# A change to a kernel

A Trainium2 kernel in raw Bass. Each change is traced through the code before it is run; then its result is given, and at the end why.

## The inputs

From the reference program:

~~~python
D_MODEL = 1024
BATCH = 1
SEQ = 256
DEPTH = 2
GRID_W = 64
CTX_LEN = 256
QBLK = 128
ROPE_THETA = 10000.0
EPS = 1e-6
NEG = -1e30
DH = 64
N_BRANCH = 4
BR_WIDTH = 8 * DH
H_A = 8
Q_LORA = 256
KV_LORA = 128
NOPE_A = 64
ROPE_A = 32
V_A = 64
H_B = 8
KV_B = 2
WINDOW = 128
H_C = 8
KH_MAX = 8
KW = 16
H_D = 8
KV_D = 2
D_FF = 256 * (-(-8 * D_MODEL // (3 * 256)))
MOD_CHUNKS = 6
IN_SPLITS = (
    ('a_cq', Q_LORA), ('a_ckv', KV_LORA), ('a_kr', ROPE_A),
    ('b_q', H_B * DH), ('b_k', KV_B * DH), ('b_v', KV_B * DH),
    ('c_q', H_C * DH), ('c_k', H_C * DH), ('c_v', H_C * DH),
    ('d_q', H_D * DH), ('d_k', KV_D * DH), ('d_v', KV_D * DH),
    ('gate', N_BRANCH * D_MODEL),
)
IN_COLS = sum(w for _, w in IN_SPLITS)
kernel_name = 'hybrid_gated_mixer_dit'
_drawn_inputs = setup_inputs
def setup_inputs(seed: int = 0) -> dict:
    key = jax.random.key(seed)
    ks = jax.random.split(key, 23)
    f32 = jnp.float32
    def nrm(k, shape, std):
        return jax.random.normal(k, shape, f32) * std
    def gain(k, n):
        return 1.0 + 0.05 * jax.random.normal(k, (DEPTH, n), f32)
    L = DEPTH
    return {
        'x': nrm(ks[0], (BATCH, SEQ, D_MODEL), 1.0),
        'c': nrm(ks[1], (BATCH, D_MODEL), 1.0),
        'ctx': nrm(ks[2], (BATCH, CTX_LEN, D_MODEL), 1.0),
        'c_ctx': nrm(ks[3], (D_MODEL,), 1.0),
        'w_mod': nrm(ks[4], (L, D_MODEL, MOD_CHUNKS * D_MODEL), 0.5 * D_MODEL ** -0.5),
        'b_mod': nrm(ks[5], (L, MOD_CHUNKS * D_MODEL), 0.02),
        'g_pre_mix': gain(ks[6], D_MODEL),
        'g_post_mix': gain(ks[7], D_MODEL),
        'g_pre_ffn': gain(ks[8], D_MODEL),
        'g_post_ffn': gain(ks[9], D_MODEL),
        'w_in': nrm(ks[10], (L, D_MODEL, IN_COLS), D_MODEL ** -0.5),
        'g_a_q': gain(ks[11], Q_LORA),
        'g_a_kv': gain(ks[12], KV_LORA),
        'w_a_uq': nrm(ks[13], (L, Q_LORA, H_A * (NOPE_A + ROPE_A)), Q_LORA ** -0.5),
        'w_a_ukv': nrm(ks[14], (L, KV_LORA, H_A * (NOPE_A + V_A)), KV_LORA ** -0.5),
        'sink_b': nrm(ks[15], (L, H_B), 0.5),
        'rpb_c': nrm(ks[16], (L, H_C, 2 * KH_MAX - 1, 2 * KW - 1), 0.2),
        'g_d_q': gain(ks[17], DH),
        'g_d_k': gain(ks[18], DH),
        'w_branch': nrm(ks[19], (L, N_BRANCH, BR_WIDTH, D_MODEL), BR_WIDTH ** -0.5),
        'w_out': nrm(ks[20], (L, D_MODEL, D_MODEL), D_MODEL ** -0.5),
        'w_ffn_in': nrm(ks[21], (L, D_MODEL, 2 * D_FF), D_MODEL ** -0.5),
        'w_ffn_out': nrm(ks[22], (L, D_FF, D_MODEL), D_FF ** -0.5),
    }
def setup_inputs(seed=0):
    import zlib
    import numpy as np
    out = dict(_drawn_inputs(seed))
    spreads = {}
    factors = {'g_pre_mix': 3.043,
     'g_post_ffn': 2.845,
     'g_a_q': 8.0,
     'g_a_kv': 4.893,
     'sink_b': 64.0,
     'rpb_c': 6.678,
     'g_d_q': 8.0,
     'g_d_k': 8.0}
    for name, (base, spread) in spreads.items():
        noise = np.random.default_rng([zlib.crc32(name.encode()), seed]).standard_normal(out[name].shape)
        drawn = base * np.exp(spread * noise) if base else spread * noise
        out[name] = jnp.asarray(drawn.astype(out[name].dtype))
    for name, factor in factors.items():
        out[name] = (out[name] * factor).astype(out[name].dtype)
    return out
~~~

## The kernel

This version passes the check below. Parts that the changes do not touch are left out, as marked.

~~~python
from contextlib import ExitStack
import math
import numpy as np
import concourse.bass as bass
from concourse import mybir
ALU = mybir.AluOpType
ACT = mybir.ActivationFunctionType
F32 = mybir.dt.float32
F32R = mybir.dt.float32r
AX_X = mybir.AxisListType.X
P = 128
DEPTH, D, SEQ, CTX, DFF, DH = 2, 1024, 256, 256, 2816, 64
NTOK = SEQ + CTX
KT = D // P
# ... lines 15 to 18 left out
QL, KVL, NOPE, ROPE = 256, 128, 64, 32
DA = NOPE + ROPE
# ... lines 21 to 38 left out
SET_PLACES = {('A', 5): (0, 0, 0, 0, .34), ('A', 7): (0, 0, 0, 0, .34, .5, .5), ('B', 7): (0, .1, .2, .35, .35, .6, .7),
              ('B', 20): (-.3, -.3, -.3, -.3, -.3, 0, 0, 0, 0, 0, 0, .34, .34, .4, .4, .4, .67, .67, .67, .67),
# ... lines 41 to 54 left out
for _n, _w in (('ident', 128), ('ones', 1), ('power', 8), ('rotB', 128), ('cosB', 256), ('sinB', 256),
# ... lines 56 to 69 left out
FARENA = 4096
RINGS = {'acc': 3, 'raw': 3, 'rawk': 1, 'tmp': 2, 'fil': 2, 'gate0': 14, 'gate': 8, 'gate2': 8, 'Q': 2, 'K': 2, 'V': 2, 'S': 2, 'P': 2, 'Pn': 2, 'T': 1,
         'PT': 2, 'pv': 1, 'w': W_RING, 'load': L_RING, 'merge': 1, 'spare': 1, 'b3': 1, 'b4': 1, 'bias': 2, 'tab': 2, 'small': 2, 'mod': 2, 'mod1': 4, 'modf': 1}
SIGNALS = {
    'pe': {
        'cin': ('c_turned',), 'par': ('par_turned',), 'xin': ('xin_turned',), 'mod0': ('mod0_pe',), 'mod0sum': (),
# ... lines 76 to 82 stand in the diff
        'un0': ('x_normed',), 'ysq': ('ysq_done',), 'hsq': ('hsq_done',), 'rowput': (), 'rowget': (), 'apA': ('ap_full', 'ap_hi'),
        'evac': ('raw_ready',), 'evacsq': ('rawsq_ready',), 'qks': ('op_hi',), 'vs': ('v_hi',), 'vas': ('va_hi',), 'tab': (), 'bias': ('bias_hi',),
        'ex': ('exp_done',), 'exB': ('exp_done',), 'sinkex': ('sink_done',), 'trs': ('pt_hi',), 'ov': ('o_hi',), 'gsig': ('gate_tanh',),
        'ms': ('m_hi',), 'fsig': ('ffn_sig',), 'fh': ('hid_hi',)},
    'dve': {
        'cin': ('c_silu', 'c_done'), 'mod0': ('mod0_dve',), 'xevd': ('xin_right',), 'mod0add': ('mod0_shift', 'mod0_scale'),
# ... lines 89 to 100 stand in the diff
          'dve': {'stat': 'widen', 'modadd': 'modbias', 'rope': 'ropeadd', 'ropeA': 'ropeaddA', 'mxB': 'sinkmin', 'ov': 'ovadd'}}
LATER = {
    'act': {'qks': 1, 'ysq': -0.5, 'gsig': -1, 'ms': 3.5, 'evac': -0.5},
    'dve': {'un_b': 0.5, 'gmul': -1, 'ystat': -0.5, 'bias': -3.5, 'split': 0.5, 'qks': 0.5, 'ovadd': 0.5, 'ms': 3.5,
        'rope': -0.5, 'vs': 0.5},
    'pool': {'rope': -2, 'gacc': 3},
    'pe': {'bcast': 0.5, 'sc': 2, 'vtr': 0.5},
# ... lines 108 to 170 left out
class Plan:
    def __init__(self):
        self.steps, self.tile = [], {}
        self.slot, self.freed, self.users = {}, {}, {r: [] for r in RINGS}
# ... lines 175 to 179 left out
    def step(self, kind, key, **facts):
        self.steps.append((kind, key, facts))
        self.made.update((name, key) for engine in SIGNALS for name in raised(engine, kind))
# ... lines 183 to 185 left out
    def take(self, ring, key, *frees):
        users = self.users[ring]
        n = RINGS[ring]
        self.slot[ring, key] = len(users) % n
        self.freed[ring, key] = users[-n] if len(users) >= n else ()
        users.append(frees)
    def gemm(self, key, pieces, src, kt_of, rows, n, frees, need=(), ring='acc'):
        self.take(ring, key, *frees)
# ... lines 194 to 198 left out
    def columns(self, kind, key, f):
        if kind in ('mm', 'mm_a', 'mm_b'):
# ... lines 201 to 204 left out
        if kind in ('gmm', 'gmm_a', 'gmm_b'):
            at = f['side'] * SEQ
            return sum(3 * ((SEQ if f['both'] and kind != 'gmm' else n) - at + 32) for *_, n in self.tile[key[0]]['members'] if at < n)
        if kind in ('ym', 'ym_a', 'ym_b'):
            return 3 * (HALF + 32) * len(f['tts'])
        if kind in ('tr', 'bcast', 'xin', 'vtr'):
# ... lines 211 to 213 left out
        if kind in ('sc', 'va_a', 'va_b'):
            return 3 * 544
        if kind == 'sc2':
            u, _, side, _ = key
            return 3 * 544 + 900 + ((4 * 288 if u[1] == 'C' else 320) if side == 'x' and u[1] in 'BC' else 0)
        if kind == 'pv':
            return 2 * (4 if key[2] == 'x' else 2) * 288
        if kind == 'modsum':
# ... lines 222 to 228 stand in the diff
        begin, seconds, later = self.clock[self.settled], SECOND.get(engine, {}), LATER[engine]
        out = []
        for i, (kind, key, f) in enumerate(self.steps):
            if kind == 'split' and (engine, key in self.on_pool) in (('dve', True), ('pool', False)):
                continue
            for part in (kind, seconds.get(kind)):
# ... lines 235 to 245 left out
def win_pieces(l, name, c0, cols=P, halves=None):
    starts = [OFF[name] + h * DH for h in halves] if halves else [OFF[name] + c0]
    return [dict(w='w_in', l=l, row=4 * j, nk=4, cols=cols, starts=starts) for j in range(2)]
def build_plan():
    p = Plan()
    S = p.steps
    def norm_stat(nm, srcs, nh, dim, n, frees):
        p.take('acc', ('stat', nm), ('stat_mean', nm))
        p.step('stat', nm, srcs=srcs, nh=nh, dim=dim, n=n)
        p.take('acc', ('bc', nm), *frees)
        p.step('bcast', nm, n=n)
    def group(key, members, pieces, of):
        p.tile[key] = dict(pieces=pieces, members=members, of=of)
        for k, ring, frees, c0, cols, n in members:
            p.take(ring, k, *frees)
            p.tile[k] = dict(group=key, ring=ring, rows=cols, n=n)
    def normed(key, l, which, side, cols, bank=None):
        p.take('fil', ('ap', key), ('ap_lo', key))
# ... lines 264 to 294 left out
    def begin(nm, l, which, first, nts, hooks):
        both = nts > 2
# ... lines 297 to 311 left out
        def low(i):
# ... lines 313 to 324 left out
        for i, (kind, side, kt) in enumerate(parts):
# ... lines 326 to 365 left out
    for l in range(DEPTH):
# ... lines 367 to 375 left out
        if l == 0:
            for kt in range(KT + 1):
                if kt < KT and kt != 4:
                    normed((nm, 0, kt), 0, 0, None, NTOK)
                if kt:
                    p.step('apB', (nm, 0, kt - 1), side=None, cols=NTOK)
# ... lines 382 to 384 left out
                    if kt == 4:
                        first_columns(1)
                        normed((nm, 0, kt), 0, 0, None, NTOK)
# ... lines 388 to 391 left out
        def proj(name, key, n, c0=0, cols=P, halves=None, frees=(), need=None):
            return p.gemm(key, win_pieces(l, name, c0, cols, halves), 'U', lambda j: range(4 * j, 4 * j + 4), cols, n,
                          frees, need or {})
        units = [('A', h, [h]) for h in range(8)] + [('B', j, [j, j + 4]) for j in range(4)] \
# ... lines 396 to 412 left out
        def pieces_then(make, cost, count=2):
            steps = []
            def first():
                steps.extend(halved(make()))
                S.append(steps.pop(0))
            return [(cost / 2, first)] + [(cost / 2, lambda: S.append(steps.pop(0)))] * (2 * count - 1)
        def chain(key, kind, n, make, ring, gen, free, rows=P, g=None):
            out = pieces_then(make, piece_cost(n, 2), 1) if kind == 'A' else pieces_then(make, piece_cost(n))
# ... lines 421 to 426 stand in the diff
            def stat():
                p.take('acc', ('stat', key), ('stat_mean', key))
                p.step('stat', key, srcs=[key], nh=2, dim=DH, n=n)
            def gain():
                p.take('acc', ('bc', key), ('normed', key))
                p.step('bcast', key, n=n)
                p.step('gn', key, bc=key, n=n, g=g)
# ... lines 434 to 439 stand in the diff
                p.take('tmp', ('rope', key), ('roped', key))
                p.step('rope', key)
            def store():
                p.take(ring, gen, free)
                p.step('qks', key, src='acc' if kind == 'C' else 'raw', rows=(0, rows), n=n, dst=(ring, gen))
            if kind != 'C':
                out.append((0, evac))
            if kind == 'D':
                out += [(2 * n, stat), (4 * n, gain)]
            if kind != 'C':
                out.append((0 if kind == 'A' else TURN, rotate))
            return out + [(0, store)]
        def v_chain(key, gen, free, make):
            out = []
            def evac():
                p.take('raw', key, ('v_turned', key))
                p.step('evac', key, rows=(0, P), n=NTOK)
            def turn():
                p.take('acc', ('vtr', key), ('v_lo', key))
                p.step('vtr', key)
# ... lines 460 to 464 left out
        def projection(u):
            _, b, j = u
            gen = kgen[u]
            qfree = ('scores', last_item[u])
            kfree = ('scores', last_item['K', gen])
            vfree = ('pv_done', last_item['K', gen][:3])
            if b == 'A':
                key, qkey = (l, 'A', 'k', j // 2), (l, 'A', 'q', j)
# ... lines 473 to 475 left out
                def kstore(h):
                    own = (l, 'A', h)
                    p.take('K', own, ('scores', last_item['K', own]))
                    p.step('qks', (l, 'A', 'kh', h), src='acc', of=key, rows=(h % 2 * DH, h % 2 * DH + NOPE), n=NTOK, dst=('K', own))
                qs = chain(qkey, 'A', nq, lambda: p.gemm(
                    qkey, [dict(w='uq', l=l, h=j)], 'cq', lambda _: range(2), DR, nq, [('roped', qkey)],
                    {0: [('op_lo', cq[1]), ('op_lo', cq[0])]}), 'Q', u, qfree, rows=DA)
                return qs if j % 2 else [*qs, (piece_cost(NTOK, 1), both), (0, lambda: kstore(j)), (0, lambda: kstore(j + 1))]
            low = b.lower()
            halves = [j, j + 4] if b in 'BD' else None
# ... lines 486 to 496 stand in the diff
            if b == 'C':
                return vs[:5] + ks + qs + vs[5:]
            if b == 'B':
                return ks[:5] + qs[:4] + [ks[5], qs[4], qs[5], ks[6], qs[6]] + vs
            k_raw, k_sum, k_norm, k_rot, k_store = ks[4:]
            q_raw, q_sum, q_norm, q_rot, q_store = qs[4:]
            v_raw, v_turn, v_store = vs[4:]
            return ks[:4] + [k_raw, *qs[:2], k_sum, *qs[2:4], q_raw, k_norm, q_sum, q_norm, k_rot, k_store, q_rot, q_store] \
                + vs[:4] + [v_raw, v_turn, v_store]
        def bias_steps(u, i):
            if i == 0:
                p.take('bias', u, ('scores', last_item[u]))
# ... lines 509 to 512 left out
        def emit(item_no):
# ... lines 514 to 522 left out
            if k < len(items):
                it = items[k]
                if it[0][1] == 'A':
                    p.take('S', it, ('exp_done', it))
                    p.step('sc', it)
                elif it[1] == first_head[it[0]]:
# ... lines 529 to 531 left out
                    p.step('sc2', it, other=other)
                    p.step('second', other)
# ... lines 534 to 536 left out
                p.step('mxB' if it[0][1] == 'B' else 'mx', it)
        def exponent(k):
            p.step('exB' if items[k][0][1] == 'B' else 'ex', items[k])
# ... lines 540 to 871 left out
        ks = [(l, f) for f in range(2)]
# ... lines 873 to 908 left out
    use = []
    for kind, key, _ in S:
        if kind in ('mm', 'mm_a', 'gmm', 'gmm_a', 'ym', 'ym_a', 'va_a') and key not in p.used:
            p.used.add(key)
            use.append(key)
    for key in use:
# ... lines 915 to 921 left out
    order, done, begun, used = [], 0, set(), set()
# ... lines 923 to 938 left out
    for kind, key, f in order:
# ... lines 940 to 945 left out
        for i, key in enumerate(keys):
# ... lines 947 to 955 left out
def build(nc, x, c, ctx, c_ctx, w_mod, b_mod, g_pre_mix, g_post_mix, g_pre_ffn, g_post_ffn, w_in, g_a_q, g_a_kv,
          w_a_uq, w_a_ukv, sink_b, bias_rows, g_d_q, g_d_k, w_branch, w_out, w_ffn_in, w_ffn_out, consts, out):
    plan = build_plan()
    tile = plan.tile
    weights = dict(w_in=w_in, w_mod=w_mod, w_branch=w_branch, w_out=w_out, w_ffn_in=w_ffn_in, w_ffn_out=w_ffn_out)
    count, total = {}, {}
    queue = {engine: plan.queue(engine) for engine in SIGNALS}
    for engine in SIGNALS:
        for kind, key, _ in queue[engine]:
# ... lines 965 to 970 left out
    for what, key in plan.loads:
# ... lines 972 to 982 left out
    with ExitStack() as es:
        def sb(name, shape, dt=F32):
            return es.enter_context(nc.sbuf_tensor(name, shape, dt))
        sem = {name: es.enter_context(nc.semaphore(name)) for name in total}
        load_sem = [es.enter_context(nc.semaphore(f"load{k}")) for k in range(L_RING)]
# ... lines 988 to 1021 left out
        tmp = sb("tmp", [P, 2, NTOK])
# ... lines 1023 to 1034 left out
        sc = sb("sc", [P, 2, KT])
# ... lines 1036 to 1039 left out
        stat = sb("stat", [P, 6, 8])
# ... lines 1041 to 1044 left out
        bank = [es.enter_context(nc.psum_tensor(f"bank{i}", [P, 512], F32)) for i in range(8)]
        def const(name, rows_=P):
            return C[0:rows_, CONST[name][0]:CONST[name][1]]
# ... lines 1048 to 1059 left out
        def y_wait(eng, nmo, dh, tt):
            g = tile['y', nmo, dh]
            key, end = ('y', nmo, dh), len(g['pieces']) - 1
            if tt == g['nts'] - 1:
                eng.wait_ge(sem['piece_used'], count['piece_used', (key, end)])
# ... lines 1065 to 1068 left out
        def acc(key):
            if ('spare', key) in plan.slot:
                return bank[5]
            return bank[6] if ('merge', key) in plan.slot else bank[plan.slot['acc', key]]
# ... lines 1073 to 1083 left out
        def raw(key):
            if ('rawk', key) in plan.slot:
                return Y[:, BT_AT:BT_AT + NTOK]
            at = RAW_AT + plan.slot['raw', key] * NTOK
            return Y[:, at:at + NTOK]
# ... lines 1089 to 1131 left out
        def last_piece(key):
            of = tile[key].get('group', key)
            return of, len(tile[of]['pieces']) - 1
# ... lines 1135 to 1142 left out
        def split_places(eng, key, f):
# ... lines 1144 to 1146 left out
            if f['src'] == 'acc':
                of = f.get('of', key)
                eng.wait_ge(sem['piece_used'], count['piece_used', last_piece(of)])
# ... lines 1150 to 1167 left out
        def v_ready(eng, l, tt):
            if tt == NTOK // P - 1:
                eng.wait_ge(sem['piece_used'], count['piece_used', (('va', l), 0)])
# ... lines 1171 to 1200 left out
        def _(sp):
# ... lines 1202 to 1223 left out
            for at, (what, key) in enumerate(plan.loads):
# ... lines 1225 to 1250 left out
                done = load_sem[plan.slot['load', key]]
                l = pc['l']
                if pc['w'] == 'uq':
                    h = pc['h']
                    head = dst.rearrange("p (k m) -> p k m", k=2)
                    sp.dma_start(head[:, :, 0:DA], w_a_uq[l, :, h * DA:(h + 1) * DA].rearrange("(k p) m -> p k m", p=P)).then_inc(done, 16)
                    for i, c0 in enumerate(SWAP):
                        at = h * DA + NOPE + c0
                        sp.dma_start(head[:, :, DA + 8 * i:DA + 8 * (i + 1)],
                                     w_a_uq[l, :, at:at + 8].rearrange("(k p) m -> p k m", p=P)).then_inc(done, 16)
                elif pc['w'] == 'ukv':
                    h0, h1 = pc['heads']
                    sp.dma_start(dst.rearrange("p (h m) -> p h m", m=DH),
                                 w_a_ukv[l].rearrange("p (h m) -> p h m", m=P)[:, h0:h1, pc['at']:pc['at'] + DH]).then_inc(done, 16)
                else:
                    w = weights[pc['w']][l, pc['b']] if 'b' in pc else weights[pc['w']][l]
                    r0 = pc['row'] * P
                    if pc.get('b') == 2:
                        c0 = pc['starts'][0]
                        by_head = w[:, c0:c0 + P].rearrange("(r t p) m -> r p t m", r=2, p=DH)
                        for r in range(2):
                            sp.dma_start(dst[r * DH:(r + 1) * DH, :].rearrange("p (t m) -> p t m", t=4), by_head[r]).then_inc(done, 16)
                        continue
                    if 'swap' in pc:
                        n = pc['cols'] - ROPE
                        sp.dma_start(dst[:, 0:n], w[r0:r0 + P, 0:n]).then_inc(done, 16)
                        for i, c0 in enumerate(SWAP):
                            at = pc['swap'] + c0
                            sp.dma_start(dst[:, n + 8 * i:n + 8 * (i + 1)], w[r0:r0 + P, at:at + 8]).then_inc(done, 16)
                        continue
                    m = pc['cols'] // len(pc['starts'])
                    for i, c0 in enumerate(pc['starts']):
                        sp.dma_start(dst.rearrange("p (k m) -> p k m", k=pc['nk'])[:, :, i * m:(i + 1) * m],
                                     w[r0:r0 + pc['nk'] * P, c0:c0 + m].rearrange("(k p) m -> p k m", p=P))\
                            .then_inc(done, 16)
# ... lines 1286 to 1292 left out
        def _(pool):
            for kind, key, f in queue['pool']:
                if kind in ('stat', 'mstat'):
                    m = f['n'] // P * f['nh']
                    pool.wait_ge(sem['stat_mean'], count['stat_mean', key])
                    if count['stat_rstd', key] > 1 and ('stat_wide', key) in count:
                        pool.wait_ge(sem['stat_wide'], count['stat_wide', key] - 1)
                    if count['stat_rstd', key] == 1:
                        pool.wait_ge(s_first, 16)
                    pool.tensor_tensor(stat[:, 1, 0:m], stat[:, 0, 0:m], const('power')[:, 0:m],
                                       ALU.pow).then_inc(sem['stat_rstd'], 1)
                elif kind in ('ystat', 'hstat'):
                    a, tt = kind[0], key[1]
                    at = 0 if a == 'y' else 3
                    pool.wait_ge(sem[a + '_mean'], count[a + '_mean', key])
                    pool.tensor_tensor(row_stat[:, at + 2, tt:tt + 1], row_stat[:, at + 1, tt:tt + 1],
                                       const('power')[:, 0:1], ALU.pow).then_inc(sem[a + '_rstd'], 1)
# ... lines 1310 to 1315 stand in the diff
                                       ALU.mult).then_inc(sem['rope_cos'], 1)
                elif kind == 'bias':
                    u, i = key
                    pool.wait_ge(sem['bias_full'], count['bias_full', key])
                    pool.wait_ge(sem['bias_hi'], count['bias_hi', key])
                    pool.tensor_tensor(bias_r(u, i, 1), Y[:, BT_AT:BT_AT + 384], bias_r(u, i, 0).bitcast(F32),
                                       ALU.subtract).then_inc(sem['bias_lo'], 1)
                elif kind == 'den':
# ... lines 1324 to 1328 left out
                    pool.tensor_tensor(prob('Pn', key).rearrange("p (m k) -> p m k", m=m),
                                       prob('P', key).rearrange("p (m k) -> p m k", m=m),
                                       small[:, plan.slot['small', key], 10:10 + m].unsqueeze(2).to_broadcast([P, m, w]),
                                       ALU.mult).then_inc(sem['prob_ready'], 1)
# ... lines 1333 to 1341 left out
                elif kind == 'gacc':
# ... lines 1343 to 1349 left out
                    pool.tensor_tensor(a, a, fil[:, plan.slot['fil', ('gate', key)], 0:f['n']],
                                       ALU.add).then_inc(sem['gate_acc'], 1)
# ... lines 1352 to 1359 left out
        def _(act):
            for kind, key, f in queue['act']:
# ... lines 1362 to 1383 left out
                elif kind == 'xsq':
# ... lines 1385 to 1387 left out
                    act.activation(fil[:, :, :].rearrange("p a b -> p (a b)"), H[:, key, :], ACT.Square,
                                   accum_out=stat[:, 5, key:key + 1]).then_inc(sem['x_squares'], 1)
                elif kind == 'un0':
                    act.wait_ge(sem['stat_rstd'], count['stat_rstd', (0, 'pre_mix')])
                    act.activation(Y[:, key * D:(key + 1) * D], H[:, key, :], ACT.Copy,
                                   scale=stat[:, 1, key:key + 1]).then_inc(sem['x_normed'], 1)
# ... lines 1394 to 1422 left out
                elif kind == 'apA':
# ... lines 1424 to 1436 left out
                    else:
                        done = 'xin_right' if kt % 2 else 'xin_left'
                        act.wait_ge(sem[done], count[done, kt])
# ... lines 1440 to 1447 left out
                elif kind in ('evac', 'evacsq'):
                    r0, r1 = f['rows']
                    n = f['n']
                    act.wait_ge(sem['piece_used'], count['piece_used', last_piece(key)])
                    src = acc(key)[r0:r1, 0:n]
                    if kind == 'evac':
                        for name, k_ in plan.freed.get(('raw', key), ()):
                            act.wait_ge(sem[name], count[name, k_])
                        act.activation(raw(key)[r0:r1, 0:n], src, ACT.Copy).then_inc(sem['raw_ready'], 1)
# ... lines 1457 to 1465 left out
                elif kind == 'vs':
                    act.wait_ge(sem['v_turned'], count['v_turned', key])
# ... lines 1468 to 1517 left out
                elif kind == 'ov':
                    act.wait_ge(sem['pv_done'], count['pv_done', key[-1]])
                    u = key[0][0]
                    if u[1:] in (('C', 0), ('D', 0)):
                        done = ('up', (u[0], KT - 1, 'CD'.index(u[1])))
                        act.wait_ge(sem['piece_used'], count['piece_used', (done, 0)])
                    hi, _, main, _ = o_places(key)
                    act.activation(hi, main, ACT.Copy).then_inc(sem['o_hi'], 1)
                elif kind == 'gsig':
                    n = f['n']
                    act.wait_ge(sem['piece_used'], count['piece_used', last_piece(('gate', key))])
# ... lines 1529 to 1538 left out
                elif kind == 'fsig':
                    n = f['n']
                    act.wait_ge(sem['piece_used'], count['piece_used', last_piece(('fa', key))])
# ... lines 1542 to 1551 left out
        def _(dve):
            for kind, key, f in queue['dve']:
# ... lines 1554 to 1577 left out
                elif kind == 'mod0add':
                    dve.wait_ge(sem['par_done'], count['par_done', 0])
                    dve.wait_ge(sem['mod0_sum'], count['mod0_sum', key])
                    for part, name in ((1, 'mod0_scale'), (0, 'mod0_shift')):
                        c0 = KT * part + 4 * key
                        dve.tensor_tensor(mod[:, 0, c0:c0 + 4, :],
                                          mod0_bank[:, 2 * c0:2 * c0 + 8].rearrange("p (c s) -> p c s", s=2),
                                          par[:, 0, c0:c0 + 4].unsqueeze(2).to_broadcast([P, 4, 2]),
                                          ALU.add).then_inc(sem[name], 1)
                elif kind == 'coef0':
# ... lines 1588 to 1590 left out
                    dve.scalar_tensor_tensor(out=coef[:, 0, 0, k0:k0 + 4, :], in0=mod[:, 0, KT + k0:KT + k0 + 4, :], scalar=1.0,
                                             in1=par[:, 0, 48 + k0:52 + k0].unsqueeze(2).to_broadcast([P, 4, 2]),
                                             op0=ALU.add, op1=ALU.mult).then_inc(sem['coef0_ready'], 1)
# ... lines 1594 to 1629 left out
                elif kind == 'modadd':
# ... lines 1631 to 1634 left out
                    dve.tensor_reduce(mod[:, l, c0:c1, 0:ns], sums[:, 0:(c1 - c0) * ns * P].rearrange("p (c s k) -> p c s k", s=ns, k=P),
                                      AX_X, ALU.add).then_inc(sem['mod_total'], 1)
                elif kind == 'modbias':
# ... lines 1638 to 1641 left out
                    dve.tensor_tensor(mod[:, l, c0:c1, 0:ns], mod[:, l, c0:c1, 0:ns],
                                      par[:, l, c0:c1].unsqueeze(2).to_broadcast([P, c1 - c0, ns]),
                                      ALU.add).then_inc(sem['mod_ready'], 1)
# ... lines 1645 to 1659 left out
                elif kind in ('stat', 'mstat'):
# ... lines 1661 to 1665 left out
                        dve.wait_ge(sem[f['after'][0]], count[f['after']])
                        sums = stat[:, 5, :]
                    if count['stat_mean', key] > 1:
                        dve.wait_ge(sem['stat_rstd'], count['stat_rstd', key] - 1)
                    dve.tensor_scalar(stat[:, 0, 0:m], sums[:, 0:m], 1.0 / f['dim'], EPS, ALU.mult,
                                      ALU.add).then_inc(sem['stat_mean'], 1)
                elif kind == 'widen':
                    m, w = f['n'] // P * f['nh'], P // f['nh']
                    dve.wait_ge(sem['stat_rstd'], count['stat_rstd', key])
                    if count['rstd_bcast', key] > 1:
                        dve.wait_ge(sem['rstd_bcast'], count['rstd_bcast', key] - 1)
                    dve.tensor_copy(wide[:, 0:f['n']].rearrange("p (m w) -> p m w", w=w),
                                    stat[:, 1, 0:m].unsqueeze(2).to_broadcast([P, m, w])).then_inc(sem['stat_wide'], 1)
# ... lines 1679 to 1687 left out
                elif kind == 'ysum':
                    nmo, tt = key
                    dve.wait_ge(sem['ysq_done'], count['ysq_done', (nmo, 0, tt)])
                    dve.tensor_scalar(row_stat[:, 0, tt:tt + 1], y_sums[:, 0, tt:tt + 1], 1.0 / D, EPS, ALU.mult,
                                      ALU.add).then_inc(sem['y_first'], 1)
                elif kind == 'ystat':
# ... lines 1694 to 1696 left out
                    dve.scalar_tensor_tensor(out=row_stat[:, 1, tt:tt + 1], in0=y_sums[:, 1, tt:tt + 1], scalar=1.0 / D,
                                             in1=row_stat[:, 0, tt:tt + 1], op0=ALU.mult,
                                             op1=ALU.add).then_inc(sem['y_mean'], 1)
                elif kind == 'hn':
                    nmo, tt, dh = key
                    dve.wait_ge(sem['y_rstd'], count['y_rstd', (nmo, tt)])
# ... lines 1703 to 1705 left out
                    dve.scalar_tensor_tensor(out=htok(tt, dh), in0=ytok(tt, dh), scalar=row_stat[:, 2, tt:tt + 1],
                                             in1=htok(tt, dh), op0=ALU.mult, op1=ALU.add).then_inc(sem['h_new'], 1)
                elif kind == 'hsum':
                    nmo, tt = key
                    dve.wait_ge(sem['hsq_done'], count['hsq_done', (nmo, tt, 0)])
                    dve.tensor_scalar(row_stat[:, 3, tt:tt + 1], h_sums[:, 0, tt:tt + 1], 1.0 / D, EPS, ALU.mult,
                                      ALU.add).then_inc(sem['h_first'], 1)
                elif kind == 'hstat':
# ... lines 1714 to 1716 left out
                    dve.scalar_tensor_tensor(out=row_stat[:, 4, tt:tt + 1], in0=h_sums[:, 1, tt:tt + 1], scalar=1.0 / D,
                                             in1=row_stat[:, 3, tt:tt + 1], op0=ALU.mult,
                                             op1=ALU.add).then_inc(sem['h_mean'], 1)
                elif kind in ('un_a', 'un_b'):
                    nmo, tt = key
                    dh, name = (0, 'un_left') if kind == 'un_a' else (1, 'un_right')
                    dve.wait_ge(sem['h_rstd'], count['h_rstd', key])
                    dve.tensor_scalar(ytok(tt, dh), htok(tt, dh), row_stat[:, 5, tt:tt + 1], None,
                                      ALU.mult).then_inc(sem[name], 1)
                elif kind == 'apB':
# ... lines 1727 to 1729 left out
                    dve.tensor_tensor(U[1][:, kt, to:to + f['cols']], fil[:, plan.slot['fil', ('ap', key)], 0:f['cols']],
                                      U[0][:, kt, to:to + f['cols']].bitcast(F32), ALU.subtract).then_inc(sem['ap_lo'], 1)
                elif kind == 'gn':
# ... lines 1733 to 1735 left out
                    dve.wait_ge(sem['raw_ready'], count['raw_ready', key])
                    dve.scalar_tensor_tensor(out=raw(key)[:, 0:n], in0=raw(key)[:, 0:n], scalar=par[:, l, col:col + 1],
                                             in1=acc(('bc', f['bc']))[:, 0:n], op0=ALU.mult,
                                             op1=ALU.mult).then_inc(sem['normed'], 1)
                elif kind == 'rope':
                    dve.wait_ge(sem['rotated'], count['rotated', key])
                    for name, k_ in plan.freed['tmp', ('rope', key)]:
                        dve.wait_ge(sem[name], count[name, k_])
                    dve.tensor_tensor(tmp[:, plan.slot['tmp', ('rope', key)], 0:SEQ], acc(('rot', key))[:, 0:SEQ], const('sinB'),
                                      ALU.mult).then_inc(sem['rope_sin'], 1)
                elif kind == 'ropeadd':
                    dve.wait_ge(sem['rope_sin'], count['rope_sin', key])
# ... lines 1748 to 1753 stand in the diff
                    dve.tensor_tensor(turned, turned, const('sinA')[DA:DR], ALU.mult).then_inc(sem['rope_sin'], 1)
                elif kind == 'ropeaddA':
                    dve.wait_ge(sem['rope_sin'], count['rope_sin', key])
                    dve.wait_ge(sem['rope_cos'], count['rope_cos', key])
                    at = raw(key)[NOPE:DA, 0:SEQ]
                    dve.tensor_tensor(at, acc(key)[DA:DR, 0:SEQ], at, ALU.add).then_inc(sem['roped'], 1)
                elif kind == 'qks':
                    places = split_places(dve, key, f)
                    dve.wait_ge(sem['op_hi'], count['op_hi', key])
                    for hi, lo, src in places:
                        ins = dve.scalar_tensor_tensor(out=lo, in0=src, scalar=put_on(key, f), in1=hi.bitcast(F32), op0=ALU.mult,
                                                       op1=ALU.subtract) if f['dst'][0] == 'Q' else \
                            dve.tensor_tensor(lo, src, hi.bitcast(F32), ALU.subtract)
                    ins.then_inc(sem['op_lo'], 1)
# ... lines 1768 to 1777 left out
                elif kind == 'bias':
# ... lines 1779 to 1783 left out
                    dve.scalar_tensor_tensor(
                        out=Y[:, BT_AT:BT_AT + 384].rearrange("p (j c) -> p j c", j=6),
                        in0=tab[:, k, :].rearrange("p (j c) -> p j c", j=6), scalar=-1.0,
                        in1=const('maskC').unsqueeze(1).to_broadcast([P, 6, GRID]), op0=ALU.mult,
                        op1=ALU.add).then_inc(sem['bias_full'], 1)
                elif kind in ('mx', 'mxB'):
# ... lines 1790 to 1793 left out
                    dve.wait_ge(sem['scores'], count['scores', key])
# ... lines 1795 to 1830 left out
                elif kind == 'ovadd':
                    _, lo, _, rest = o_places(key)
                    dve.wait_ge(sem['o_rest'], count['o_rest', key])
                    dve.tensor_tensor(lo, rest, lo.bitcast(F32), ALU.add).then_inc(sem['o_lo'], 1)
                elif kind == 'gmul':
# ... lines 1836 to 1838 left out
                    dve.wait_ge(sem['piece_used'], count['piece_used', last_piece(('up', key))])
# ... lines 1840 to 1845 left out
                    dve.scalar_tensor_tensor(out=dst, in0=gate_tile(key)[:, 0:n], scalar=1.0,
                                             in1=acc(('up', key))[:, 0:n], op0=ALU.add,
                                             op1=ALU.mult).then_inc(sem['gate_mul'], 1)
# ... lines 1849 to 1855 left out
                elif kind == 'fsig':
# ... lines 1857 to 1859 left out
                    dve.tensor_tensor(t, t, acc(('fa', key))[:, 0:n], ALU.mult).then_inc(sem['ffn_silu'], 1)
                elif kind == 'fh':
                    n = f['n']
                    dve.wait_ge(sem['ffn_silu'], count['ffn_silu', key])
                    dve.wait_ge(sem['piece_used'], count['piece_used', last_piece(('fb', key))])
                    for name, k_ in plan.freed['fil', ('ffn', key)]:
                        dve.wait_ge(sem[name], count[name, k_])
                    dve.tensor_tensor(fil[:, plan.slot['fil', ('ffn', key)], 0:n],
                                      tmp[:, plan.slot['tmp', ('ffn', key)], 0:n], acc(('fb', key))[:, 0:n],
                                      ALU.mult).then_inc(sem['ffn_h'], 1)
        @block.tensor
        def _(pe):
# ... lines 1872 to 1876 left out
            for kind, key, f in queue['pe']:
# ... lines 1878 to 1894 left out
                elif kind in ('mm', 'mm_a', 'mm_b'):
# ... lines 1896 to 1914 left out
                    if kind != 'mm_a':
                        ins.then_inc(sem['piece_used'], 1)
# ... lines 1917 to 1964 left out
                elif kind in ('ym', 'ym_a', 'ym_b'):
# ... lines 1966 to 1982 left out
                    if kind != 'ym_a':
                        ins.then_inc(sem['piece_used'], 1)
# ... lines 1985 to 1998 left out
                elif kind in ('gmm', 'gmm_a', 'gmm_b'):
# ... lines 2000 to 2020 left out
                    for part in parts:
                        pe.wait_ge(sem['ap_lo'], count['ap_lo', (nm, part, kt)])
# ... lines 2023 to 2025 left out
                    if kind != 'gmm_a':
                        ins.then_inc(sem['piece_used'], 1)
# ... lines 2028 to 2033 left out
                    ins.then_inc(sem['rstd_bcast'], 1)
                elif kind == 'rot':
                    for name, k_ in plan.freed['acc', ('rot', key)]:
                        pe.wait_ge(sem[name], count[name, k_])
                    ready = 'normed' if f['normed'] else 'raw_ready'
# ... lines 2039 to 2044 stand in the diff
                    pe.wait_ge(sem['raw_ready'], count['raw_ready', key])
                    for tt in range(4):
                        ins = pe.transpose(acc(('vtr', key))[:, tt * P:(tt + 1) * P], raw(key)[:, tt * P:(tt + 1) * P], ident)
                    ins.then_inc(sem['v_turned'], 1)
                elif kind == 'sc':
                    u, h, side, qt = key
                    pe.wait_ge(sem['op_lo'], count['op_lo', (u[0], 'A', 'q', u[2])])
                    pe.wait_ge(sem['op_lo'], count['op_lo', (u[0], 'A', 'kh', u[2])])
                    pe.wait_ge(sem['op_lo'], count['op_lo', (u[0], 'kr')])
                    for name, k_ in plan.freed['S', key]:
                        pe.wait_ge(sem[name], count[name, k_])
                    q = [staged('Q', u, a)[0:DA, :] for a in range(2)]
# ... lines 2057 to 2064 left out
                    ins.then_inc(sem['scores'], 1)
                elif kind == 'sc2':
# ... lines 2067 to 2070 left out
                    pe.wait_ge(sem['op_lo'], count['op_lo', (l, b, 'q', j)])
                    pe.wait_ge(sem['op_lo'], count['op_lo', (l, b, 'k', gen[2])])
# ... lines 2073 to 2075 left out
                    q, k = ([staged(ring, gen_, a) for a in range(2)] for ring, gen_ in (('Q', u), ('K', gen)))
                    halves = (slice(0, DH), slice(DH, P))
                    biased = side == 'x' and b in 'BC'
                    for t in range(1 if side == 'x' else 2):
                        qs = slice(qt * P, (qt + 1) * P) if side == 'x' else slice(SEQ + t * P, SEQ + (t + 1) * P)
                        ks = slice(0, NTOK) if side == 'x' else slice(SEQ, NTOK)
                        to = slice(0, NTOK) if side == 'x' else slice(t * CTX, (t + 1) * CTX)
                        for i, (qa, ka) in enumerate(((0, 0), (0, 1), (1, 0))):
                            for it, r in zip(both, halves):
                                ins = pe.matmul(s_bank(it)[:, to], q[qa][r, qs], k[ka][r, ks], start=i == 0,
                                                stop=i == 2 and not biased, skip_group_check=biased)
                                if i == 2 and not biased and t == (0 if side == 'x' else 1):
                                    ins.then_inc(sem['scores'], 1)
                    for i, it in enumerate(both if biased else ()):
# ... lines 2090 to 2100 left out
                        ins.then_inc(sem['scores'], 1)
                elif kind in ('va_a', 'va_b'):
# ... lines 2103 to 2107 left out
                        pe.wait_ge(sem['op_lo'], count['op_lo', (l, 'ckv')])
                        pe.wait_ge(sem['w_hi'], count['w_hi', key])
                        pe.wait_ge(sem[plan.lo[key]], count[plan.lo[key], key])
                    three(acc(('va', l, tt))[:, :], [operand('ckv', a, 0, NTOK)[:, tt * P:(tt + 1) * P] for a in range(2)],
                          [w_slice(key, a, 0) for a in range(2)], True, True)\
                        .then_inc(sem['va_done' if kind == 'va_a' else 'piece_used'], 1)
# ... lines 2114 to 2139 left out
def constant_table():
# ... lines 2141 to 2144 left out
    def rope(d, rows_):
        half = d // 2
        inv = 10000.0 ** (-np.arange(half // 2, dtype=np.float64) * 2.0 / half)
        cos, sin, rot = np.ones((d, SEQ)), np.zeros((d, SEQ)), np.zeros((d, d))
# ... lines 2149 to 2157 left out
    cos, sin, rot = rope(DH, P)
# ... lines 2159 to 2161 left out
    cos, sin, rot = rope(ROPE, DA)
# ... lines 2163 to 2169 left out
    c0 = np.clip(qc - KWIN // 2, 0, GRID - KWIN)
# ... lines 2171 to 2203 left out
~~~

## The check

Each version is built for the chip and then run in the instruction-level simulator with its race detector on. The run must end, and the outputs must be finite and agree with the reference within bounds. A version can fail by a data race, a semaphore race, a deadlock, NaN or inf, wrong values, a read of memory that it has not written, or a refusal by the build. The simulator fills memory that was never written with NaN and refuses most reads of bytes that still belong to an earlier tile.

## Change 1, to the kernel above

~~~diff
--- before.py
+++ after.py
@@ -76,7 +76,7 @@
         'mod0turn': ('mod0_sum',), 'init': (), 'mm': ('piece_used',), 'mm_a': (), 'mm_b': ('piece_used',),
         'gmm': ('piece_used',), 'gmm_a': (), 'gmm_b': ('piece_used',), 'ym': ('piece_used',), 'ym_a': (), 'ym_b': ('piece_used',),
         'yend': ('y_done',), 'warm': (), 'modsum': ('mod_sum',), 'ut': ('u_turned',), 'stat': ('stat_sum',), 'bcast': ('rstd_bcast',),
-        'rot': ('rotated',), 'vtr': ('v_turned',), 'sc': ('scores',), 'sc2': ('scores',), 'second': ('scores',),
+        'rot': ('rotated',), 'rotB': ('rotatedB',), 'vtr': ('v_turned',), 'sc': ('scores',), 'sc2': ('scores',), 'second': ('scores',),
         'tr': ('p_turned',), 'pv': ('pv_done',), 'va_a': ('va_done',), 'va_b': ('piece_used',)},
     'act': {
         'cin': ('c_sig',), 'mod0row': ('mod0_row',), 'init': (), 'xev': ('xin_left',), 'split': ('w_hi',), 'xsq': ('x_squares',),
@@ -89,12 +89,12 @@
         'coef0': ('coef0_ready',), 'init': (), 'par': ('par_done',), 'split': ('w_lo_dve',), 'modw': ('mod_first', 'mod_acc'),
         'modadd': ('mod_total',), 'modbias': ('mod_ready',), 'coef': ('coef_ready',), 'mstat': ('stat_mean',), 'stat': ('stat_mean',), 'widen': ('stat_wide',),
         'yg': ('y_scaled',), 'ysum': ('y_first',), 'ystat': ('y_mean',), 'hn': ('h_new',), 'hsum': ('h_first',), 'hstat': ('h_mean',),
-        'un_a': ('un_left',), 'un_b': ('un_right',), 'apB': ('ap_lo',), 'gn': ('normed',), 'rope': ('rope_sin',), 'ropeadd': ('roped',), 'ropeA': ('rope_sin',), 'ropeaddA': ('roped',),
+        'un_a': ('un_left',), 'un_b': ('un_right',), 'apB': ('ap_lo',), 'gn': ('normed',), 'rope': ('rope_sin',), 'ropeadd': ('roped',), 'ropeB': ('rope_sin',), 'rotB': ('roped',), 'ropeA': ('rope_sin',), 'ropeaddA': ('roped',),
         'qks': ('op_lo',), 'vs': ('v_lo',), 'vas': ('va_lo',), 'bias': ('bias_full',), 'mx': ('min_ready',), 'mxB': ('min_ready',),
         'sinkmin': ('least_ready',), 'sinksum': ('sum_ready',), 'den': ('rec_ready',), 'trs': ('pt_lo',), 'ov': ('o_rest',),
         'ovadd': ('o_lo',), 'gmul': ('gate_mul',), 'ms': ('m_lo',), 'fsig': ('ffn_silu',), 'fh': ('ffn_h',)},
     'pool': {
-        'stat': ('stat_rstd',), 'mstat': ('stat_rstd',), 'ystat': ('y_rstd',), 'hstat': ('h_rstd',), 'rope': ('rope_cos',), 'ropeA': ('rope_cos',),
+        'stat': ('stat_rstd',), 'mstat': ('stat_rstd',), 'ystat': ('y_rstd',), 'hstat': ('h_rstd',), 'rope': ('rope_cos',), 'ropeA': ('rope_cos',), 'ropeB': ('rope_cos',),
         'bias': ('bias_lo',), 'den': ('prob_ready',), 'split': ('w_lo_pool',), 'gacc': ('gate_acc',), 'fh': ('hid_lo',)},
 }
 SECOND = {'act': {'exB': 'sinkex'},
@@ -222,7 +222,7 @@
             return 262 * f['sides'] * MOD_COLS // P
         if kind == 'stat':
             return 540 * f['n'] // P * len(f['srcs'])
-        if kind == 'rot':
+        if kind in ('rot', 'rotB'):
             return 4 * SEQ
         return f['times'] * 288 if kind == 'warm' else 0
     def queue(self, engine):
@@ -421,6 +421,9 @@
             def evac():
                 p.take('raw', key, ('op_hi', key), ('op_lo', key))
                 p.step('evac', key, rows=(0, rows), n=n)
+                if kind == 'B':
+                    p.take('tmp', ('rope', key), ('rotatedB', key))
+                    p.step('ropeB', key)
                 if kind == 'D':
                     p.take('fil', key, ('stat_sum', key))
                     p.step('evacsq', key, rows=(0, rows), n=n)
@@ -434,6 +437,10 @@
             def rotate():
                 if kind == 'A':
                     p.step('ropeA', key)
+                    return
+                if kind == 'B':
+                    p.take('acc', ('rot', key), ('roped', key))
+                    p.step('rotB', key)
                     return
                 p.take('acc', ('rot', key), ('rope_sin', key))
                 p.step('rot', key, normed=kind == 'D')
@@ -486,11 +493,13 @@
             own = j * P if b == 'C' else 0
             done = 'op_lo' if b == 'C' else 'rawsq_ready' if b == 'D' else 'raw_ready'
             qkey, nkey, vkey = ((l, b, x, j) for x in 'qkv')
+            def turned(k):
+                return [('rope_sin', k)] if b == 'B' else []
             qs = chain(qkey, b, nq, lambda: proj(low + '_q', qkey, nq, c0=j * P, halves=halves,
-                                                 frees=[(done, qkey)]), 'Q', u, qfree, g=(l, 83))
+                                                 frees=[(done, qkey)] + turned(qkey)), 'Q', u, qfree, g=(l, 83))
             if gen != u and j:
                 return qs
-            ks = chain(nkey, b, NTOK, lambda: proj(low + '_k', nkey, NTOK, c0=own, frees=[(done, nkey)]),
+            ks = chain(nkey, b, NTOK, lambda: proj(low + '_k', nkey, NTOK, c0=own, frees=[(done, nkey)] + turned(nkey)),
                        'K', gen, kfree, g=(l, 84))
             vs = v_chain(vkey, gen, vfree, lambda: proj(low + '_v', vkey, NTOK, c0=own,
                                                            frees=[('raw_ready', vkey)]))
@@ -1310,6 +1319,9 @@
                 elif kind == 'rope':
                     pool.wait_ge(sem['rotated'], count['rotated', key])
                     pool.tensor_tensor(raw(key)[:, 0:SEQ], raw(key)[:, 0:SEQ], const('cosB'), ALU.mult).then_inc(sem['rope_cos'], 1)
+                elif kind == 'ropeB':
+                    pool.wait_ge(sem['raw_ready'], count['raw_ready', key])
+                    pool.tensor_tensor(raw(key)[:, 0:SEQ], raw(key)[:, 0:SEQ], const('cosB'), ALU.mult).then_inc(sem['rope_cos'], 1)
                 elif kind == 'ropeA':
                     pool.wait_ge(sem['raw_ready'], count['raw_ready', key])
                     pool.tensor_tensor(raw(key)[0:DA, 0:SEQ], raw(key)[0:DA, 0:SEQ], const('cosA', DA),
@@ -1748,6 +1760,17 @@
                     dve.wait_ge(sem['rope_cos'], count['rope_cos', key])
                     dve.tensor_tensor(raw(key)[:, 0:SEQ], raw(key)[:, 0:SEQ], tmp[:, plan.slot['tmp', ('rope', key)], 0:SEQ],
                                       ALU.add).then_inc(sem['roped'], 1)
+                elif kind == 'ropeB':
+                    dve.wait_ge(sem['raw_ready'], count['raw_ready', key])
+                    for name, k_ in plan.freed['tmp', ('rope', key)]:
+                        dve.wait_ge(sem[name], count[name, k_])
+                    dve.tensor_tensor(tmp[:, plan.slot['tmp', ('rope', key)], 0:SEQ], acc(key)[:, 0:SEQ], const('sinB'),
+                                      ALU.mult).then_inc(sem['rope_sin'], 1)
+                elif kind == 'rotB':
+                    dve.wait_ge(sem['rotatedB'], count['rotatedB', key])
+                    dve.wait_ge(sem['rope_cos'], count['rope_cos', key])
+                    dve.tensor_tensor(raw(key)[:, 0:SEQ], acc(('rot', key))[:, 0:SEQ], raw(key)[:, 0:SEQ], ALU.add)\
+                        .then_inc(sem['roped'], 1)
                 elif kind == 'ropeA':
                     dve.wait_ge(sem['raw_ready'], count['raw_ready', key])
                     turned = acc(key)[DA:DR, 0:SEQ]
@@ -2039,6 +2062,12 @@
                     pe.wait_ge(sem[ready], count[ready, key])
                     pe.matmul(acc(('rot', key))[:, 0:SEQ], const('rotB'), raw(key)[:, 0:SEQ],
                               start=True, stop=True).then_inc(sem['rotated'], 1)
+                elif kind == 'rotB':
+                    for name, k_ in plan.freed['acc', ('rot', key)]:
+                        pe.wait_ge(sem[name], count[name, k_])
+                    pe.wait_ge(sem['rope_sin'], count['rope_sin', key])
+                    pe.matmul(acc(('rot', key))[:, 0:SEQ], const('rotB'), tmp[:, plan.slot['tmp', ('rope', key)], 0:SEQ],
+                              start=True, stop=True).then_inc(sem['rotatedB'], 1)
                 elif kind == 'vtr':
                     for name, k_ in plan.freed['acc', ('vtr', key)]:
                         pe.wait_ge(sem[name], count[name, k_])
~~~

### Trace

1. The hunks in order.
- PE `SIGNALS`: new kind `rotB` raises a new semaphore `rotatedB`.
- DVE `SIGNALS`: `ropeB` raises `rope_sin`, `rotB` raises `roped`. Pool `SIGNALS`: `ropeB` raises `rope_cos`.
- `columns`: `rotB` costs `4 * SEQ`, a planning number.
- `evac()`: for B, takes a `tmp` slot freed by `rotatedB` and adds step `ropeB`.
- `rotate()`: for B, takes an `acc` bank for `('rot', key)` freed by `roped`, adds step `rotB` and returns.
- `projection`: the `acc` bank of a B q or k projection is freed by `raw_ready` and also `rope_sin`.
- Pool `ropeB`: `raw *= cosB` in place, after `raw_ready`.
- DVE `ropeB`: `tmp = acc(key) * sinB`. DVE `rotB`: `raw = acc(rot) + raw`.
- PE `rotB`: matmul of `rotB` with the `tmp` slot into `acc(('rot', key))`.

2. Arithmetic. Before the change: `out = cos*x + sin*(R x)`, with `R x` from `pe.matmul(acc(rot), const('rotB'), raw)`. After: `out = cos*x + R(sin*x)`. Row i of `R x` is ±x at the partner row p(i). The old term is `sin[i]*(±x[p(i)])` and the new term is `±sin[p(i)]*x[p(i)]`. Are the two equal? Only if `sin[i] == sin[p(i)]`. `rope` builds `cos, sin, rot` with `rot` a separate `(d, d)` matrix and `inv` holding `half // 2` = 16 frequencies for d = 64, one per rotated pair. If the sign sits in `rot`, both rows of a pair share the same sine and the forms agree. If the sign sits in `sin`, the term flips sign. The lines that fill `sin` and `rot` are left out, so the printed code shows no mismatch.

3. PSUM bank of the projection, `acc(key)`. PE writes it and raises `piece_used`. ACT `evac` waits on `piece_used` and reads it: `act.activation(raw(key)..., src, ACT.Copy).then_inc(sem['raw_ready'], 1)`. DVE `ropeB` now reads the same bank. Can ACT and DVE be in the bank together? The Trainium skill, page "PSUM — Partial Sum Buffer", states that two engines on one bank and quadrant collide even when both only read. `dve.wait_ge(sem['raw_ready'], count['raw_ready', key])` holds the DVE read until the ACT copy has completed, and that copy followed the last matmul. `evacsq`, the second ACT reader, is not added for B. For B, `qks` has `src='raw'`, so it does not read this bank.

4. Reuse of that bank. The next PE writer waits on `plan.freed`, which now holds `('raw_ready', key)` and `('rope_sin', key)`. The DVE read is therefore finished before the bank is overwritten. The v projection keeps `frees=[('raw_ready', vkey)]`, and `v_chain` has no `ropeB`.

5. The `raw` slot. ACT writes all n columns. Pool `ropeB` waits on `raw_ready` and scales columns 0:256 in place. The old Pool step waited on `rotated` because PE read `raw`. Does any instruction still read unscaled `raw`? DVE `ropeB` reads `acc(key)` and PE `rotB` reads `tmp`, so none does. DVE `rotB` waits on `rope_cos` before it reads and writes `raw`. `qks` then needs `roped`. Its wait lies in `split_places`, in lines left out. The name and key `('roped', key)` are still raised for B, now by DVE `rotB`. The `raw` frees `op_hi` and `op_lo` are untouched.

6. The `tmp` ring, 2 slots of `[P, NTOK]` fp32. For B unit 0 the order is `ks[:5] + qs[:4] + [ks[5], qs[4], qs[5], ks[6], qs[6]] + vs`, that is k pieces, k evac, q pieces, k rotate, q evac, q rotate, k store, q store. k takes slot s and q takes slot s+1. The next B q takes slot s and waits on `('rotatedB', k)`, which is raised on the matmul that read the slot. PE waits on `rope_sin` before reading, so columns 0:256 are written first. A D `rope` after B waits on `rotatedB` through the same `plan.freed['tmp', ...]` loop, and `SIGNALS` gives that name a count. A first B take after an older user waits on that user's free in the loop inside `ropeB`.

7. The `acc` ring, 3 banks, assuming the `gemm` take happens at the first piece. For unit 0: k takes a, q takes a+1, rot-k takes a+2, rot-q takes a, and v takes a+1. rot-q waits on `raw_ready(k)` and `rope_sin(k)`, both raised at k evac, earlier in the plan. v waits on `raw_ready(q)` and `rope_sin(q)`, from q evac. The `vtr` take gets a+2 and waits on `roped(k)`, from DVE `rotB(k)`. That step needs only `rotatedB(k)` and `rope_cos(k)`, both from earlier steps. For units 1 to 3, q and rot-q each take a bank of the ring, and the later user of rot-q's bank waits on `roped(q)`. DVE reads the rot bank only after `rotatedB`, and `start=True` gives the single matmul a clean overwrite.

8. Deadlock through reordering. `LATER` has no entry for `ropeB` or `rotB`, so these steps stay at plan position. Can a shifted step block them? ACT `evac` moves by -0.5 and depends only on PE and the `raw` frees. DVE `qks` and ACT `qks` move later, after `rotB`. The D `rope` moves earlier, by -0.5 on DVE and -2 on Pool, and waits on PE `rot`. In D unit 0, `k_rot` comes after about eleven chain entries. A cycle needs it to pass a B `rotB` or `ropeB` that PE must see first, and those belong to earlier B units, ahead of their stores. The units of the shift and the sort are in lines left out, so a cycle cannot be shown.

9. Semaphore counts. `rope_sin` is raised only on DVE, `rope_cos` only on Pool, `roped` only on DVE and `rotatedB` only on PE. Counts come from each engine's `queue`, so they follow the new order. `SECOND` maps `rope` to `ropeadd` and has no entry for `ropeB` or `rotB`, so each key raises `rope_sin` and `roped` once. The PSUM page states that the ScalarE, VectorE and GpSimdE queues are strict FIFO and that matmuls complete in program order. A count is therefore met by one defined increment. One semaphore is added.

10. Operands. DVE `ropeB` has one PSUM input (`acc`) and one SBUF input. DVE `rotB` has the same mix. The PSUM page allows at most one PSUM tensor input per VectorE instruction, and both steps satisfy that. Pool touches only `raw` and `cosB`, both in SBUF. The matmul takes `tmp` (declared through `sb` with default `F32`) as its moving operand, shape 128×256, and writes 256 fp32 columns, 1 KiB of a 2 KiB bank. All operands start at partition 0. DVE `ropeB` writes `tmp` and DVE `rotB` writes `raw`, each behind semaphores from the other engines.

11. Weighing. No printed line shows a certain fault. The open points are the sign convention of `sinB` (step 2) and the queue shifts (step 8), both in omitted lines. The riskiest new access is the DVE read of the projection bank. It is closed in front by the `raw_ready` wait and behind by `turned(k)` adding `rope_sin` to the frees. The version is expected to pass.

Verdict before the run: it passes the check (chance of passing: 80 in 100).

### Result

The version passed the check. It also gave the right result on a Trainium2 chip.

## Why change 1 passed

A near version failed with a data race:

~~~text
PsumBankConflict: PSUM bank conflict (core 0): Activation READ(bank0) and the earlier DVE READ(bank0) both use PSUM bank 0, partitions 0-31, and nothing orders them: the earlier instruction is DVE instruction #200 and engine Activation is only synchronized with DVE instructions through #198.
Prior Instruction I-8674 : DVE TensorTensor wait:S[piece_used]>=46 out=[dt.float32@tmp_set:[[1024, 128], [1, 256]]] in=[dt.float32@bank0_set:[[512, 128], [1, 256]], dt.float32@C_set+521:[[1355, 128], [1, 256]]] op=AluOpType.mult  update:S[rope_sin]++1
[cut]
~~~

From that version to this one:

~~~diff
--- before.py
+++ after.py
@@ -1762,5 +1762,5 @@
                                       ALU.add).then_inc(sem['roped'], 1)
                 elif kind == 'ropeB':
-                    dve.wait_ge(sem['piece_used'], count['piece_used', last_piece(key)])
+                    dve.wait_ge(sem['raw_ready'], count['raw_ready', key])
                     for name, k_ in plan.freed['tmp', ('rope', key)]:
                         dve.wait_ge(sem[name], count[name, k_])
~~~

The change gives the PSUM bank of a B projection a second reader. ScalarE copies `acc(key)` into `raw(key)` in `evac`, and VectorE now reads `acc(key)[:, 0:SEQ]` in `ropeB`. The deciding rule comes from the Trainium skill, page "PSUM — Partial Sum Buffer": two engines on one bank and 32-partition quadrant collide, reads against reads included, and colliding readers mostly get wrong data.

`dve.wait_ge(sem['raw_ready'], count['raw_ready', key])` keeps the two apart, since `raw_ready` is raised on the ScalarE copy itself. That copy waits on `piece_used`, so VectorE also follows the last matmul.

The near version waited on `piece_used` instead. Both readers then followed the matmul, and neither waited for the other. The message names I-8674, a DVE `TensorTensor` with `wait:S[piece_used]>=46` that reads `bank0_set`, writes 256 columns of `tmp_set` and raises `rope_sin`: the `ropeB` multiply. It is DVE instruction #200, and Activation was synchronized only through #198. The Activation instruction is cut from the message; the printed code leaves the `evac` copy as the only ScalarE read of that bank for a B key, since `chain` adds `evacsq` for D alone and `qks` reads `raw`. Message and skill page agree.

At the other end, `turned(k)` adds `rope_sin` to the bank's frees, so the next matmul group waits for the VectorE read. No run of a version without it is shown.

The trace in hindsight. Step 3 decided it: it named the read-against-read collision of ScalarE and VectorE on `acc(key)` and closed it with the `raw_ready` wait, the one line the near version changed. Two counts in the trace are false, and neither touches the verdict. Step 2 calls the 16 frequencies of `inv` one per rotated pair, but 64 rows form 32 pairs. Step 8 puts `k_rot` after about eleven chain entries, while the printed order has fourteen before it.

Some steps rested on left-out lines, among them step 2 on the lines that fill `sin` and `rot`, step 5 on the `roped` wait inside `split_places`, and step 8 on the queue sort. Step 7 assumed that `gemm` takes its bank at the first piece.

The right values, on the chip too, settle step 2: `R(sin*x)` matches `sin*(R x)` for this table. The completed runs show that the cycle feared in step 8 did not form.

To carry over. When a change lets a second engine read a PSUM bank that ScalarE or VectorE already evacuates, check that it waits on the first reader's completion and not only on the matmul, since two reads of one bank and quadrant collide. Check also that the new reader's signal joins the waits of the bank's next writer.
